# A change to a kernel

A Trainium2 kernel in Tile. Each change is traced through the code before it is run; then its result is given, and at the end why.

## The inputs

From the reference program:

~~~python
D_MODEL = 1024
BATCH = 1
SEQ = 1024
DEPTH = 1
N_MEM = 256
D_MIX = D_MODEL
POOL_WIDTH = D_MIX // 2
POOL_WINDOWS = (2, 4, 8, 16)
POOL_GROUPS = len(POOL_WINDOWS)
POOL_GROUP_DIM = POOL_WIDTH // POOL_GROUPS
SGU_WIDTH = D_MIX - POOL_WIDTH
SGU_HEADS = 4
SGU_HEAD_DIM = SGU_WIDTH // SGU_HEADS
CHUNK = 128
D_IN_PROJ = POOL_WIDTH + 2 * SGU_WIDTH
XATTN_HEADS = 4
XATTN_HEAD_DIM = D_MODEL // XATTN_HEADS
D_FF = 2816
CONV_WIDTH = 3
EPS = 1e-6
kernel_name = "hybrid_pool_sgu_memxattn_convffn"
_drawn_inputs = setup_inputs
def setup_inputs(seed: int = 0) -> dict:
    key = jax.random.key(seed)
    ks = jax.random.split(key, 24)
    f32 = jnp.float32
    n = lambda k, shape, s: (jax.random.normal(k, shape, f32) * s)
    gain = lambda k, shape: 1.0 + 0.05 * jax.random.normal(k, shape, f32)
    L = DEPTH
    return {
        "x": jax.random.normal(ks[0], (BATCH, SEQ, D_MODEL), f32),
        "mem": jax.random.normal(ks[1], (BATCH, N_MEM, D_MODEL), f32),
        "norm_mix_g": gain(ks[2], (L, D_MODEL)),
        "w_in": n(ks[3], (L, D_MODEL, D_IN_PROJ), D_MODEL ** -0.5),
        "pool_w": n(ks[4], (L, POOL_GROUPS, POOL_GROUP_DIM, POOL_GROUP_DIM), POOL_GROUP_DIM ** -0.5),
        "pool_scale": 1.0 + 0.1 * jax.random.normal(ks[5], (L, POOL_WIDTH), f32),
        "sgu_g": gain(ks[6], (L, SGU_WIDTH)),
        "sgu_w": n(ks[7], (L, SGU_HEADS, CHUNK, CHUNK), CHUNK ** -0.5),
        "sgu_b": 1.0 + 0.05 * jax.random.normal(ks[8], (L, SGU_HEADS, CHUNK), f32),
        "w_out": n(ks[9], (L, D_MIX, D_MODEL), D_MIX ** -0.5),
        "norm_xattn_g": gain(ks[10], (L, D_MODEL)),
        "mem_norm_g": gain(ks[11], (L, D_MODEL)),
        "wq": n(ks[12], (L, D_MODEL, D_MODEL), D_MODEL ** -0.5),
        "wk": n(ks[13], (L, D_MODEL, D_MODEL), D_MODEL ** -0.5),
        "wv": n(ks[14], (L, D_MODEL, D_MODEL), D_MODEL ** -0.5),
        "wo": n(ks[15], (L, D_MODEL, D_MODEL), D_MODEL ** -0.5),
        "norm_ffn_g": gain(ks[16], (L, D_MODEL)),
        "w_up": n(ks[17], (L, D_MODEL, 2 * D_FF), D_MODEL ** -0.5),
        "conv_w": n(ks[18], (L, CONV_WIDTH, 2 * D_FF), CONV_WIDTH ** -0.5),
        "conv_b": n(ks[19], (L, 2 * D_FF), 0.02),
        "w_down": n(ks[20], (L, D_FF, D_MODEL), D_FF ** -0.5),
        "final_norm_g": gain(ks[21], (D_MODEL,)),
    }
def setup_inputs(seed=0):
    import zlib
    import numpy as np
    out = dict(_drawn_inputs(seed))
    spreads = {}
    factors = {'sgu_g': 4.086,
     'sgu_b': 3.144,
     'norm_xattn_g': 8.0,
     'mem_norm_g': 8.0,
     'conv_b': 27.457,
     'norm_ffn_g': 8.0}
    for name, (base, spread) in spreads.items():
        noise = np.random.default_rng([zlib.crc32(name.encode()), seed]).standard_normal(out[name].shape)
        drawn = base * np.exp(spread * noise) if base else spread * noise
        out[name] = __import__('jax').numpy.asarray(drawn.astype(out[name].dtype))
    for name, factor in factors.items():
        out[name] = (out[name] * factor).astype(out[name].dtype)
    return out
~~~

## The kernel

This version passes the check below. Parts that the changes do not touch are left out, as marked.

~~~python
from contextlib import ExitStack
import concourse.bass as bass
import concourse.tile as tile
from concourse import mybir
from concourse.masks import make_identity
from concourse._compat import with_exitstack
F32 = mybir.dt.float32
F32R = mybir.dt.float32r
AF = mybir.ActivationFunctionType
ALU = mybir.AluOpType
AX = mybir.AxisListType
ET = mybir.EngineType
P = 128
D = 1024
S = 1024
M = 256
NT = S // P
KT = D // P
DFF = 2816
NF = DFF // P
EPS = 1e-6
WINDOWS = (2, 4, 8, 16)
NPAR = 8 * 4 + 4 + 4 + 44 * 4
@with_exitstack
def kernel_body(ctx: ExitStack, tc: tile.TileContext, a, out: bass.AP):
    nc = tc.nc
    pool = ctx.enter_context(tc.tile_pool(name="sb", bufs=1))
    ps_attn = ExitStack()
    psum = ps_attn.enter_context(
        tc.tile_pool(name="ps", bufs=2, space=bass.MemoryType.PSUM, reuse_waits="tile")
    )
    dram = ctx.enter_context(tc.tile_pool(name="dram", bufs=1, space=bass.MemoryType.DRAM))
    ctx.enter_context(tc.manual_schedule(engines={ET.PE, ET.SP}))
    slot = {}
    hslot = {}
    res = [pool.tile([P, D], F32, name=f"res{i}") for i in range(NT)]
    rawb = [pool.tile([P, 1024], F32, name=f"raw{i}") for i in range(2)]
    wb = [pool.tile([P, 1024], F32R, name=f"wb{i}") for i in range(4)]
    tb = [None] * 4
    def renew(i, dt):
        slot[i] = pool.tile([P, 2048], dt, tag=f"slot{i}", name=f"slot{i}")
    def renew_half(i, h, dt):
        hslot[i, h] = pool.tile([P, 1024], dt, tag=f"h{i}_{h}", name=f"h{i}_{h}")
    def renew_temp(i, dt):
        tb[i] = pool.tile([P, 1024], dt, tag=f"tb{i}", name=f"tb{i}")
    def renew_misc(dt):
        return pool.tile([P, 1024], dt, tag="misc", name="misc")
    def half(i, h):
        if i in slot:
            return slot[i][:, h * 1024 : (h + 1) * 1024]
        return hslot[i, h]
    def quarter(s, k):
        return half(s, k % 4 // 2)[:, k % 2 * 512 : k % 2 * 512 + 512]
    for i in range(16):
        if i == 7 or i > 11:
            for h in range(2):
                renew_half(i, h, F32R if i == 7 else F32)
        else:
            renew(i, F32R)
    for i in range(4):
        renew_temp(i, F32)
    misc = renew_misc(F32R)
    ident = pool.tile([P, P], F32, name="ident")
    ones = pool.tile([P, P], F32, name="ones")
    par = pool.tile([P, NPAR], F32, name="par")
    small = pool.tile([P, 192], F32, name="small")
    keep = pool.tile([P, 32], F32, name="keep")
    mhalf = pool.tile([P, 1], F32, name="mhalf")
    inv = pool.tile([P, 16], F32, name="inv")
    def f32(ap):
        return ap.bitcast(F32)
    def big():
        return psum.tile([P, 1024], F32, tag="big", name="big")
    def sm():
        return psum.tile([P, 512], F32, tag="sm", name="sm", bufs=4)
# ... lines 76 to 80 left out
    def tiny(n=1):
        if nsmall[0] + n > 192:
            nsmall[0] = 0
        i = nsmall[0]
        nsmall[0] += n
        return small[:, i : i + n]
    raws = [list(rawb)]
    nraw = [0]
    def raw():
        r = raws[0][nraw[0] % len(raws[0])]
        nraw[0] += 1
        return r
    nw = [0]
    def wpair():
        i = nw[0] % 2
        nw[0] += 1
        return wb[2 * i], wb[2 * i + 1]
    nt = [0]
    trange = [[0, 1, 2, 3]]
    def temp():
        t = tb[trange[0][nt[0] % len(trange[0])]]
        nt[0] += 1
        return t
    def mm(o, l, r, start, stop, more=False):
        i = nc.tensor.matmul(o, l, r, start=start, stop=stop, skip_group_check=more)
    def mm3(o, lh, ll, rh, rl, start, stop, more=False):
        mm(o, lh, rh, start, False, more)
        mm(o, lh, rl, False, False, more)
        mm(o, ll, rh, False, stop, more)
    def transpose(o, i_):
        i = nc.tensor.transpose(o, i_, ident)
    copied = [None]
    def split(src, hi, lo, scale=None):
        if scale is None:
            copied[0] = nc.scalar.copy(hi, src)
            nc.vector.tensor_tensor(lo, src, f32(hi), ALU.subtract)
        else:
            nc.scalar.activation(hi, src, AF.Copy, scale=scale)
            nc.vector.scalar_tensor_tensor(lo, src, scale, f32(hi), ALU.mult, ALU.subtract)
    def load(dst, src):
        nc.sync.dma_start(dst, src)
    def rstd_row(src, r, junk=None):
        ss, v = tiny(), tiny()
        nc.scalar.activation(temp() if junk is None else junk, src, AF.Square, accum_out=ss)
        nc.vector.tensor_scalar(v, ss, 1.0 / D, EPS, ALU.mult, ALU.add)
        nc.gpsimd.tensor_tensor(r, v, mhalf, ALU.pow)
        return r
    def stream(src_ap, k, parts=1):
        r = raw()
        load(r.rearrange("p (k n) -> p k n", k=k), src_ap)
        hi, lo = wpair()
        with tc.high_priority():
            for q in range(parts):
                c = slice(q * 1024 // parts, (q + 1) * 1024 // parts)
                split(r[:, c], hi[:, c], lo[:, c])
        return (hi.rearrange("p (k n) -> p k n", k=k), lo.rearrange("p (k n) -> p k n", k=k))
    nc.vector.memset(mhalf, -0.5)
# ... lines 138 to 145 left out
    def xT(t, k):
        v = lambda s: quarter(s, k)
        return v(4 * t + k // 4), v(4 * t + 2 + k // 4)
    vw = lambda k: tuple(slot[s + k // 4].rearrange("p (k n) -> p k n", k=4)[:, k % 4] for s in (8, 10))
    raws[0] = [half(s, h) for s in (12, 13, 14, 15) for h in (0, 1)] + list(rawb)
    def xload(t, kp):
        r = raw().rearrange("p (k n) -> p k n", k=2)
        load(r, a["xT"][t, kp])
        return r
    def xsplit(t, kp, r):
        for j in range(2):
            k = 2 * kp + j
            hi, lo = xT(t, k)
            split(r[:, j], hi, lo, pg1[:, k : k + 1])
    rx, rv = [], []
    for kp in range(4):
        r, q = (raw().rearrange("p (k n) -> p k n", k=2) for _ in range(2))
        for j in (0, 1) if kp < 2 else (slice(0, 2),):
# ... lines 164 to 166 left out
            load(q[:, j], a["w_v"][kp][:, j])
        rx.append(r)
        rv.append(q)
    load(par[:, 24:NPAR], a["params"][:, 24:NPAR])
    for i in range(4):
        load(res[i], a["x"][i])
    rxb = [xload(1, 0), xload(1, 1)]
    for kp in range(4):
        for j in range(2):
            k = 2 * kp + j
            split(rx[kp][:, j], *xT(0, k), pg1[:, k : k + 1])
            split(rv[kp][:, j], *vw(k))
    rxb += [xload(1, 2), xload(1, 3)]
    for i in range(4, 8):
# ... lines 181 to 184 left out
    for k in range(KT):
        wh, wl = vw(k)
        xh, xl = xT(0, k)
        for t in range(4):
            c = slice(t * P, (t + 1) * P)
            mm3(vps[t], xh[:, c], xl[:, c], wh, wl, k == 0, k == KT - 1)
    rstd1 = [rstd_row(res[i], keep[:, i : i + 1]) for i in range(4)]
    for kp in range(4):
# ... lines 193 to 195 left out
    def v_norm(i, ps):
        nc.scalar.activation(vn[i], ps, AF.Gelu, scale=rstd1[i])
        st, mv, vr, rs = tiny(6), tiny(2), tiny(), tiny()
        nc.vector.bn_stats(st, vn[i])
        nc.vector.bn_aggr(mv, st)
        nc.vector.tensor_scalar(vr, mv[:, 1:2], EPS, None, ALU.add)
        nc.gpsimd.tensor_tensor(rs, vr, mhalf, ALU.pow)
        nc.vector.tensor_scalar(vn[i], vn[i], mv[:, 0:1], rs, ALU.subtract, ALU.mult)
    for i in range(4):
        v_norm(i, vps[i])
    sgw = half(14, 0)[:, 0:512].rearrange("p (h t) -> p h t", h=4)
    sgb = half(14, 0)[:, 512:1024]
    load(sgw, a["sgu_w"])
    load(sgb, a["sgu_b"].broadcast_to([P, 512]))
# ... lines 210 to 212 left out
    for i in range(4, 8, 2):
        b = big()
        for j in range(2):
            c = slice((i + j - 4) * P, (i + j - 3) * P)
            for k in range(KT):
                xh, xl = xT(1, k)
                mm3(b[:, j * 512 : (j + 1) * 512], xh[:, c], xl[:, c], *vw(k), k == 0, k == KT - 1)
        for j in range(2):
            v_norm(i + j, b[:, j * 512 : (j + 1) * 512])
    wf = [[[dram.tile([P, 1024], F32, tag=f"wf{k}_{cc}_{x}", name=f"wf{k}_{cc}_{x}") for x in range(2)]
           for cc in range(2)] for k in range(7)]
    nform = [0]
    def form_load(cc):
        for j in range(2):
            for n in range(2):
                load(res[2 * j + n].rearrange("p (k n) -> p k n", k=2), a["w_out"][n, 2 + cc if j == 0 else cc])
    def make_form(f, s, hi, lo):
# ... lines 230 to 237 left out
        elif s == 6:
            minus(f22, f22, f12)
        split((f11, f12, f12, f21, f21, f22, f22)[s], hi, lo)
        return (0, 1, 2, 5, 3, 6, 4)[s]
    def form(cc, s):
        o = 4 + 2 * (nform[0] % 2)
        nform[0] += 1
        hi, lo = (res[o + x].bitcast(F32R) for x in range(2))
        return wf[make_form(res[:4], s, hi, lo)][cc], hi, lo
    def form_store(place, hi, lo):
        nc.sync.dma_start(place[0], f32(hi))
        nc.sync.dma_start(place[1], f32(lo))
    pu_raw = []
    def pu_load(m):
        if m < 8:
            r = raw()
            load(r.rearrange("p (k n) -> p k n", k=8), a["w_pu"][m])
            pu_raw.append(r)
    def in_proj(m):
        pu_load(m + 1)
        r = pu_raw[m]
        hi, lo = wpair()
        with tc.high_priority():
            for q in range(2):
                c = slice(q * 512, (q + 1) * 512)
                split(r[:, c], hi[:, c], lo[:, c])
        wh, wl = (x.rearrange("p (k n) -> p k n", k=8) for x in (hi, lo))
        b = big()
        for t in range(2):
            for k in range(KT):
                xh, xl = xT(t, k)
                mm3(b[:, t * 512 : (t + 1) * 512], wh[:, k], wl[:, k], xh, xl, k == 0, k == KT - 1)
        return b
    for i in range(8, 12):
        renew(i, F32)
    Ay = lambda j, cc: slot[8 + 2 * j + cc].rearrange("p (c n) -> p c n", c=2)
    plan = [(cc, s) for cc in (1, 0) for s in range(7)]
    made = []
    def form_steps(n):
        for _ in range(n):
            if len(made) == 2 or (made and not plan):
                form_store(*made.pop(0))
            if plan:
                if plan[0][1] == 0:
                    form_load(plan[0][0])
                made.append(form(*plan.pop(0)))
    plw = misc.rearrange("p (s g d) -> p s g d", s=2, g=4)
    pl = half(15, 0)[:, :512]
    load(pl, a["pool_w"])
    split(pl, misc[:, :512], misc[:, 512:])
    pu_load(0)
    trange[0] = [1, 2, 3]
# ... lines 290 to 321 left out
    for i in (14, 15):
        for h in range(2):
            renew_half(i, h, F32R)
    def window(g, b):
        win = WINDOWS[g]
        p = tb[1]
        nc.vector.tensor_tensor(p, b, R, ALU.mult)
        src, w, n = p, 1, 0
        bufs = [half(12, g % 2), half(13, g % 2)]
        while w < win:
            dst = bufs[n % 2]
# ... lines 333 to 338 left out
        nc.vector.scalar_tensor_tensor(src[:, e:], src[:, e:], 1.0 / win, p[:, e:], ALU.mult, ALU.subtract)
        split(src, tb[2], tb[3])
    def pool_out(g):
        b = big()
        for t in range(2):
            c = slice(t * 512, (t + 1) * 512)
            mm3(b[:, c], plw[:, 0, g], plw[:, 1, g], tb[2][:, c], tb[3][:, c], True, True)
        nc.scalar.activation(Ay(1, g // 2)[:, g % 2], b, AF.Copy, scale=pps[:, g : g + 1])
# ... lines 347 to 356 left out
    def add_res(i, n, ps):
        r = res[i][:, n * 512 : (n + 1) * 512]
        nc.vector.tensor_tensor(r, r, ps, ALU.add)
    four = lambda x: x.rearrange("p (c n) -> p c n", c=2)
    halves = lambda i: [half(i, h) for h in range(2)]
    class Seven:
        outs = ([(0, 0)], [(1, 1)], [(1, 0)], [(1, 0)], [(1, 1)], [(0, 0)], [(0, 1)])
        def __init__(self, part, forms, order, a_set, b_set, last=(5, 6)):
            self.part, self.forms, self.a_set, self.b_set = part, forms, a_set, b_set
            self.steps = [(k, cc) for k in (0, 1, 2, 3, 4, *last) for cc in order]
            self.in_val = (1, 3, 5) if last[0] == 5 else (1, 3)
            self.ops = {}
            self.bank = self.val = None
        def operands(self, d):
            if d >= 14:
                return
            k, cc = self.steps[d]
            B = self.b_set(d)
            for x in range(2):
                load(f32(B[x]), self.forms[k][cc][x])
            A = self.a_set(d)
            j, t = ((0, 0), (0, 1), (0, 1), (1, 1), (0, 0), (1, 0), (0, 1))[k]
            split(self.part(j, t, cc), four(A[0]), four(A[1]))
            self.ops[d] = [four(x) for x in (*A, *B)]
        def sums(self, d):
# ... lines 382 to 393 left out
        def evict(self, k, i):
            for t, n in self.outs[k]:
                add_res(4 * t + i, n, (self.val if k in self.in_val else self.bank)[i])
        def multiply(self, d, rows=range(4)):
            k, cc = self.steps[d]
            ah, al, bh, bl = self.ops[d]
            fresh = k in (0, 1, 5)
            for i in rows:
                cols = slice(i * P, (i + 1) * P)
                o = (self.val if k in self.in_val else self.bank)[i]
                for c in range(2):
                    first, last = d % 2 == 0 and c == 0, d % 2 == 1 and c == 1
                    mm3(o, ah[:, c, cols], al[:, c, cols], bh[:, c], bl[:, c], fresh and first, last, not fresh)
        def evict_step(self, d):
            if d >= 2:
                for i in (0, 1) if d % 2 == 0 else (2, 3):
                    self.evict(self.steps[d][0] - 1, i)
    def wide():
        v = [big(), big()]
        return [v[i // 2][:, i % 2 * 512 : i % 2 * 512 + 512] for i in range(4)]
# ... lines 414 to 433 left out
    def mem_split(q, r):
        for j in range(4):
            k = 4 * q + j
            split(r[:, j], memT[0][:, k], memT[1][:, k], pgm[:, k : k + 1])
    mem_diag = []
    def mem_row():
        b = big()
        for q in range(2):
            mm(b[:, q * P : (q + 1) * P], ones, mem_diag[q], True, True)
        nc.vector.tensor_copy(Rm, b[:, :256])
    rstd2 = {}
    def token_rstd(i):
        rstd2[i] = rstd_row(res[i], keep[:, 16 + i : 17 + i])
    mem_raw = []
    mem_first = []
    for d in range(14):
# ... lines 450 to 461 left out
        if d == 5:
            nc.vector.tensor_scalar(pg2s, pg2, 1.0 / 16, None, ALU.mult)
            for q in range(2):
                mem_raw.append(raw().rearrange("p (k m) -> p k m", k=4))
                load(mem_raw[q], a["memT"][:, 4 * q : 4 * q + 4])
        if d in (7, 8):
            mem_split(d - 7, mem_raw[d - 7])
            mem_raw.append(raw())
            load(mem_raw[-1], a["mem"][d - 7])
        if d in (9, 10):
# ... lines 472 to 477 left out
        if d in (11, 12):
            mem_first.append(stream(a["wk"][d - 11], 8))
        if d == 11:
            for q in range(2):
                mem_diag.append(misc[:, 256 + q * P : 256 + (q + 1) * P])
                nc.vector.tensor_scalar(mem_diag[q], ident, keep[:, 8 + q : 9 + q], None, ALU.mult)
        if d in (12, 13):
# ... lines 485 to 492 left out
    for i in range(8, 12):
        renew(i, F32R)
    for i in (12, 13):
        for h in range(2):
            renew_half(i, h, F32R)
    def mem_proj(w, dst):
        for q in range(4):
# ... lines 500 to 511 left out
            t = t.rearrange("p (j m) -> p j m", j=2)
            split(t, dst[0][:, 2 * q : 2 * q + 2], dst[1][:, 2 * q : 2 * q + 2])
    mem_proj(a["wk"], kT)
    mem_proj(a["wv"], vT)
    bf = [[dram.tile([P, 1024], F32, tag=f"bf{j}_{n}", name=f"bf{j}_{n}") for n in range(2)] for j in range(2)]
    wfa = [[[dram.tile([P, 1024], F32, tag=f"wfa{k}_{cc}_{x}", name=f"wfa{k}_{cc}_{x}") for x in range(2)]
            for cc in range(2)] for k in range(7)]
    renew(6, F32)
    for h in range(2):
        renew_half(7, h, F32)
    heads = [(n, h) for h in (1, 3, 0, 2) for n in range(2)]
    wo_raw = []
    def wo_load():
        if len(wo_raw) < len(heads):
            n, h = heads[len(wo_raw)]
            wo_raw.append(raw())
            load(wo_raw[-1].rearrange("p (k n) -> p k n", k=2), a["wo"][n, h])
    for _ in range(3):
        wo_load()
    def B_head(i):
# ... lines 532 to 534 left out
        with tc.high_priority():
            split(wo_raw[i], hi, lo)
        wh, wl = (w.rearrange("p (k n) -> p k n", k=2) for w in (hi, lo))
        f = half(6 + h // 2, n)
        for mt in range(2):
            b = sm()
# ... lines 541 to 549 left out
    def form_a(cc, s):
        quarters = [half(6 + j, n) for j in range(2) for n in range(2)]
        if (cc, s) == (1, 0):
            for q in range(4):
                load(quarters[q], bf[q // 2][q % 2])
        hi, lo = halves(4 + nform[0] % 2)
        nform[0] += 1
        return wfa[make_form(quarters, s, hi, lo)][cc], hi, lo
    def form_steps_a(n):
        for _ in range(n):
            if len(made) == 2 or (made and not plan_a):
                form_store(*made.pop(0))
            if plan_a:
                made.append(form_a(*plan_a.pop(0)))
    def turn(src, hi, lo):
        for q in range(2):
            b = sm()
            for j in range(4):
                k = 4 * q + j
                transpose(b[:, j * P : (j + 1) * P], src[:, k * P : (k + 1) * P])
            b = b.rearrange("p (k t) -> p k t", k=4)
            split(b, hi[:, 4 * q : 4 * q + 4], lo[:, 4 * q : 4 * q + 4])
    x2 = {}
    def x2_turn(i):
        t = temp()
        nc.vector.tensor_scalar(t, res[i], rstd2[i], None, ALU.mult)
        hi, lo = wpair()
        x2[i] = tuple(w.rearrange("p (k t) -> p k t", k=8) for w in (hi, lo))
        turn(t, *x2[i])
    def streams_done():
        x2_turn(0)
        raws[0] = list(rawb)
        nraw[0] = 0
        trange[0] = [0, 1, 2, 3]
    Aw = lambda dt: (half(8 + dt // 2, dt % 2), half(12 + dt // 2, dt % 2))
    for dt in range(KT):
        if dt == KT - 1:
            streams_done()
        wh, wl = stream(a["wqT"][dt], 8, 2)
        if dt % 2:
            bs = [sm(), sm()]
        else:
            b = big()
            bs = [b[:, :512], b[:, 512:]]
        for h in range(4):
            for j in range(2):
                k = 2 * h + j
                o = bs[h // 2][:, h % 2 * M : (h % 2 + 1) * M]
                mm3(o, wh[:, k], wl[:, k], kT[0][:, k], kT[1][:, k], j == 0, j == 1)
        if dt % 2:
            for q in range(2):
                split(bs[q], *(x[:, q * 512 : (q + 1) * 512] for x in Aw(dt)), pg2s[:, dt : dt + 1])
        else:
            split(b, *Aw(dt), pg2s[:, dt : dt + 1])
    pr = {}
    def scores(i):
        b = big()
        xh, xl = x2.pop(i)
        for n in range(2):
            c = slice(n * 512, (n + 1) * 512)
            for k in range(KT):
                ah, al = Aw(k)
                mm3(b[:, c], xh[:, k], xl[:, k], ah[:, c], al[:, c], k == 0, k == KT - 1)
        nm, sums, rc = tiny(4), tiny(4), tiny(4)
        nc.vector.tensor_reduce(nm, b.rearrange("p (h m) -> p h m", h=4), AX.X, ALU.max, negate=True)
        p = temp()
        for h in range(4):
            c = slice(h * M, (h + 1) * M)
            nc.scalar.activation(p[:, c], b[:, c], AF.Exp, bias=nm[:, h : h + 1], accum_out=sums[:, h : h + 1])
        nc.vector.reciprocal(rc, sums)
        p3 = p.rearrange("p (h m) -> p h m", h=4)
        nc.vector.tensor_tensor(
            p3, p3, rc.rearrange("p (h o) -> p h o", o=1).broadcast_to([P, 4, M]), ALU.mult
        )
        pr[i] = p
    for i in range(4):
        renew(i, F32)
    Pp = lambda j, cc: slot[2 * j + cc].rearrange("p (c n) -> p c n", c=2)
    def p_turn(i):
        src = pr.pop(i)
        for q in range(2):
            b = sm()
            for j in range(4):
                k = 4 * q + j
                transpose(b[:, j * P : (j + 1) * P], src[:, k * P : (k + 1) * P])
            b = b.rearrange("p (k t) -> p k t", k=4)
            for cc in range(2):
                nc.scalar.copy(Pp(q, cc)[:, :, i * P : (i + 1) * P], b[:, 2 * cc : 2 * cc + 2])
    nw[0] += 1
    x2_turn(1)
    for i in range(8):
        scores(i)
        form_steps_a(2)
        if i + 2 < 8:
            x2_turn(i + 2)
        if 1 <= i < 7:
            p_turn(i - 1)
    form_steps_a(2)
    p_turn(6)
    blk = {"B11": (0, 1), "B21": (2, 3), "B12": (4, 10), "B22": (5, 11),
           "T1": (14, 15), "T2": (8, 9), "T3": (12, 13), "T4": (6, 10)}
    def xb(name, k):
        return tuple(quarter(s, k) for s in blk[name])
    g3 = misc
    load(g3, a["g3"].broadcast_to([P, D]))
    trange[0] = [0, 1, 2, 3]
    xs = {}
    def norm3_a(i):
        t, ss, v, r = temp(), tiny(), tiny(), keep[:, i : i + 1]
        nc.scalar.activation(t, res[i], AF.Square, accum_out=ss)
        xs[i] = t, ss, v, r
    def norm3_b(i):
        t, ss, v, r = xs[i]
        nc.vector.tensor_scalar(v, ss, 1.0 / D, EPS, ALU.mult, ALU.add)
        nc.gpsimd.tensor_tensor(r, v, mhalf, ALU.pow)
    def norm3_c(i):
        t, ss, v, r = xs[i]
        nc.vector.scalar_tensor_tensor(t, res[i], r, g3, ALU.mult, ALU.mult)
    def x3_turn(i):
        src = xs.pop(i)[0]
        c = slice((i % 4) * P, (i % 4 + 1) * P)
        turned = []
        for q in range(2):
            b = sm()
            for j in range(4):
                k = 4 * q + j
                transpose(b[:, j * P : (j + 1) * P], src[:, k * P : (k + 1) * P])
            turned.append(b.rearrange("p (k t) -> p k t", k=4))
        for q, b in enumerate(turned):
            split(b, *(slot[s].rearrange("p (k n) -> p k n", k=4)[:, :, c] for s in blk[f"B{q + 1}{i // 4 + 1}"]))
        for q, b in enumerate(turned):
            s = (8 if i > 3 else 6) + q
            if s in slot:
                nc.scalar.copy(slot[s].rearrange("p (k n) -> p k n", k=4)[:, :, c], b)
            else:
                for h in range(2):
                    whole = half(s, h).rearrange("p (k n) -> p k n", k=2)
                    nc.scalar.copy(whole[:, :, c], b[:, 2 * h : 2 * h + 2])
    NC = NF // 2
    ring = [rawb[0][:, :512], rawb[0][:, 512:], rawb[1][:, :512], rawb[1][:, 512:], misc[:, :512]]
    rA11, rA21, rA22, rA12, rS1 = ring
    def hl(t):
        return t[:, :512], t[:, 512:]
    def blk4(ap):
        return ap.rearrange("p (k f) -> p k f", k=4)
    def load_pair(kind, c):
        f0, f1 = (kind * NF + 2 * c + j for j in range(2))
        load(blk4(rA11), a["w_up"][f0, :, 0:4])
        load(blk4(rA21), a["w_up"][f1, :, 0:4])
        load(blk4(rA22), a["w_up"][f1, :, 4:8])
        load(blk4(rA12), a["w_up"][f0, :, 4:8])
    def first_weights(kind):
        parts = wb if kind else halves(14) + halves(15)
        for r, w in zip((rA11, rA12, rA21, rA22), parts):
            split(r, *hl(w))
        return parts
    in_order = ExitStack()
    in_order.enter_context(tc.manual_schedule(engines={ET.DVE, ET.Activation}))
    A_sets = [None, 12, 8, 9, 12, 8, 9, 12, 8, 9, 12, 6, 0, 12]
    B_sets = [4, 13, 10, 11, 13, 10, 11, 13, 10, 11, 13, 7, 1, 13]
    att = Seven(
        lambda j, t, cc: Pp(j, cc)[:, :, t * 512 : (t + 1) * 512],
        wfa,
        (0, 1),
        lambda d: wb[2:] if d == 0 else halves(A_sets[d]),
        lambda d: halves(4) if d == 0 else halves(B_sets[d]),
        (6, 5),
    )
    att.operands(0)
    att.operands(1)
    att.bank = wide()
    wparts = {}
    for d in range(14):
        if d == 0:
            load_pair(1, 0)
            att.multiply(0)
            p_turn(7)
            att.sums(2)
            att.operands(2)
            att.sums(3)
            continue
        if d == 2:
            att.val = [sm() for _ in range(4)]
        if d == 9:
            renew(6, F32R)
            for h in range(2):
                renew_half(7, h, F32R)
        if d == 10:
            renew(0, F32R)
            renew(1, F32R)
            for i in (8, 9):
                renew(i, F32)
        if d < 10:
            att.operands(d + 2)
            att.sums(d + 3)
            att.multiply(d)
            att.evict_step(d)
        if d == 2:
            wparts[1] = first_weights(1)
            load_pair(0, 0)
        if d == 5:
            wparts[0] = first_weights(0)
        if d == 9:
            for i in range(4):
                att.evict(4, i)
                norm3_a(4 + i)
        if d == 10:
            for i in (4, 5):
                norm3_b(i)
                norm3_c(i)
            att.operands(12)
            norm3_b(6)
            norm3_b(7)
            att.multiply(10)
        if d == 11:
            x3_turn(4)
            norm3_c(6)
            att.multiply(11, (0, 1))
            att.evict(6, 0)
            att.evict(6, 1)
            x3_turn(5)
            att.multiply(11, (2, 3))
            att.evict(6, 2)
            att.evict(6, 3)
            att.operands(13)
            norm3_c(7)
        if d == 12:
            att.multiply(12, (0, 1))
            x3_turn(6)
            att.multiply(12, (2, 3))
            x3_turn(7)
        if d == 13:
            load_pair(0, 1)
            att.multiply(13)
    for i in range(4):
        att.evict(5, i)
        norm3_a(i)
    for i in range(4):
        renew(i, F32R)
    renew(6, F32)
    for h in range(2):
        renew_half(7, h, F32)
    ps_attn.close()
    psum = ctx.enter_context(
        tc.tile_pool(name="ps2", bufs=4, space=bass.MemoryType.PSUM, reuse_waits="tile")
    )
    bank = [psum.tile([P, 512], F32, tag=f"bank{q}", name=f"bank{q}", bufs=1) for q in range(4)]
    act = [[dram.tile([P, 1024], F32, tag=f"act{c}_{j}", name=f"act{c}_{j}") for j in range(2)] for c in range(NC)]
    def product(o, w, name, start=True, stop=True, more=False):
        wh, wl = (blk4(x) for x in hl(w))
        for k in range(4):
            xh, xl = xb(name, k)
            mm3(o, wh[:, k], wl[:, k], xh, xl, start and k == 0, stop and k == 3, more)
    H = [[tb[0], tb[1]], [tb[2], tb[3]]]
    ntv = [0]
    def conv_sum(kind, c, j):
        h, f = H[kind][j], kind * NF + 2 * c + j
        w = lambda q: pconv[:, f, q : q + 1]
        o = half(4, ntv[0] % 2)
        ntv[0] += 1
        stt = nc.vector.scalar_tensor_tensor
        nc.scalar.activation(o, h, AF.Identity, bias=w(3), scale=w(2))
        stt(o[:, 1:], h[:, : S - 1], w(1), o[:, 1:], ALU.mult, ALU.add)
        stt(o[:, 2:], h[:, : S - 2], w(0), o[:, 2:], ALU.mult, ALU.add)
        return o
    def conv_gate(kind, c, j, o):
        sg = half(7, j)
        if kind == 0:
            nc.scalar.activation(sg, o, AF.Silu)
        else:
            nc.vector.tensor_tensor(sg, sg, o, ALU.mult)
            nc.sync.dma_start(act[c][j], sg)
    def conv(kind, c, j):
        conv_gate(kind, c, j, conv_sum(kind, c, j))
    todo = [(kind, c, q) for c in range(1, NC) for kind in range(2) for q in range(7)]
    ready = {}
    nprep = [0]
    def prepare():
        if nprep[0] >= len(todo):
            return
        kind, c, q = todo[nprep[0]]
        w = wb[nprep[0] % 4]
        ready[kind, c, q] = w
        nprep[0] += 1
        sub = lambda o, x, y: nc.vector.tensor_tensor(o, x, y, ALU.subtract)
        with tc.high_priority():
            if q == 0 and (kind, c) != (0, 1):
                load_pair(kind, c)
            split((rA11, rA12, rA11, rA21, rS1, rA22, rA12)[q], *hl(w))
            if q == 0:
                nc.vector.tensor_tensor(rS1, rA21, rA22, ALU.add)
                sub(rA21, rA11, rA21)
                sub(rA11, rS1, rA11)
            if q == 1:
                sub(rA12, rA12, rA11)
    def pair(kind, c, after=None):
        X, Z, Y, V = val if kind else bank
        (c11, c12), (c21, c22) = (hl(H[kind][j]) for j in range(2))
        add = lambda o, x: nc.vector.tensor_tensor(o, o, x, ALU.add)
        def go(q, o, xname, start=True):
            product(o, ready.pop((kind, c, q)), xname, start, True, not start)
            prepare()
            if after is not None:
                after(q)
        go(0, X, "B11")
        nc.scalar.copy(c11, X)
        go(1, Z, "B21")
        add(c11, Z)
        go(2, X, "T2", False)
        nc.scalar.copy(c21, X)
        go(3, Y, "T3")
        add(c21, Y)
        go(4, X, "T1", False)
        nc.scalar.copy(c22, X)
        add(c22, Y)
        go(5, V, "T4")
        add(c21, V)
        conv(kind, c, 1)
        go(6, X, "B22", False)
        nc.scalar.copy(c12, X)
        conv(kind, c, 0)
    tt = nc.vector.tensor_tensor
    def plain(o, t, wa, wc):
        product(o, wa, f"B1{t + 1}", True, False)
        product(o, wc, f"B2{t + 1}", False)
    w11, w21, w12, w22 = (halves(i) for i in (6, 7, 8, 9))
    def xh(name, h):
        return tuple(half(s, h) for s in blk[name])
    (v11, v12, v21, v22), (g11, g12, g21, g22) = wparts[1], wparts[0]
    both = range(2)
    for h in both:
        tt(w22[h], w22[h], w12[h], ALU.subtract)
    for i in range(4):
        norm3_b(i)
        norm3_c(i)
    plain(bank[0], 1, v11, v12)
    plain(bank[1], 1, v21, v22)
    x3_turn(0)
    x3_turn(1)
    for h in both:
        split(w22[h], *xh("T3", h))
    plain(bank[2], 1, g11, g12)
    x3_turn(2)
    x3_turn(3)
    plain(bank[3], 1, g21, g22)
    for kind in (1, 0):
        for j in both:
            nc.scalar.copy(hl(H[kind][j])[1], bank[2 * (1 - kind) + j])
    renew(4, F32)
    val = [sm() for _ in range(4)]
    for h in both:
        tt(w12[h], w12[h], w11[h], ALU.subtract)
        tt(w11[h], w11[h], w22[h], ALU.add)
        tt(w21[h], w21[h], w11[h], ALU.subtract)
    plain(val[0], 0, g11, g12)
    nc.scalar.copy(hl(H[0][0])[0], val[0])
    plain(val[1], 0, g21, g22)
    nc.scalar.copy(hl(H[0][1])[0], val[1])
    sums0 = [conv_sum(0, 0, 0)]
    for h in both:
        split(w12[h], *xh("T1", h))
    plain(val[2], 0, v11, v12)
    prepare()
    prepare()
    renew(8, F32R)
    renew(9, F32R)
    for h in both:
        split(w11[h], *xh("T2", h))
    sums0.append(conv_sum(0, 0, 1))
    plain(val[3], 0, v21, v22)
    prepare()
    renew(6, F32R)
    for h in both:
        split(w21[h], *xh("T4", h))
    for j in both:
        nc.scalar.copy(hl(H[1][j])[0], val[2 + j])
        renew_half(7, j, F32)
    in_order.close()
    for j in both:
        conv_gate(0, 0, j, sums0[j])
    for j in both:
        conv(1, 0, j)
    big_tags = [0, 1, 2, 3, 8, 9, 6, 10, 5, 11, 4]
    small_tags = [(12, 0), (12, 1), (13, 0), (13, 1), (14, 0), (14, 1), (15, 0), (15, 1), (7, 0), (7, 1), None]
    G = [None] * NC
    U = [None] * NC
    def A(c, t, j):
        return act[c][j][:, t * 512 : (t + 1) * 512]
    def B(c, j, n):
        return a["w_down"][2 * c + j, :, n * 512 : (n + 1) * 512]
    def load_first(c):
        renew(big_tags[c], F32)
        G[c] = slot[big_tags[c]].rearrange("p (q n) -> p q n", q=4)
        load(G[c][:, 0], A(c, 0, 0))
        load(G[c][:, 1], B(c, 0, 0))
    def load_second(c):
        if small_tags[c] is None:
            u = renew_misc(F32)
        else:
            renew_half(*small_tags[c], F32)
            u = hslot[small_tags[c]]
        U[c] = u.rearrange("p (q n) -> p q n", q=2)
        load(U[c][:, 0], A(c, 1, 0))
        load(U[c][:, 1], B(c, 0, 1))
        load(G[c][:, 3], B(c, 1, 1))
    def load_third(c):
        load(G[c][:, 2], A(c, 1, 1))
    sets = [(tb, 0), (wb, 0), (wb, 2)] * 2 + [(tb, 2)]
    sets += [(tb, 0), (wb, 0), (wb, 2), (tb, 2)] * 18
    renewed = set()
    def operands(t, *srcs):
        bufs, i = sets[t]
        if bufs is tb and i not in renewed:
            renewed.add(i)
            renew_temp(i, F32R)
            renew_temp(i + 1, F32R)
        hi, lo = bufs[i], bufs[i + 1]
        if len(srcs) == 1:
            v = lambda x: x.rearrange("p (q n) -> p q n", q=2)
            split(srcs[0], v(hi), v(lo))
        else:
            for q in range(2):
                split(srcs[q], hi[:, q * 512 : (q + 1) * 512], lo[:, q * 512 : (q + 1) * 512])
        return hi, lo
    def multiply(o, w, i, start, stop, more):
        hi, lo = w
        cols = slice(i * P, (i + 1) * P)
        mm3(o, hi[:, cols], lo[:, cols], hi[:, 512:], lo[:, 512:], start, stop, more)
    sub = lambda o, x, y: nc.vector.tensor_tensor(o, x, y, ALU.subtract)
    none = lambda c: None
    def sum7(c):
        sub(U[c], U[c], G[c][:, 0::3])
    def sum6(c):
        tt(U[c][:, 0], G[c][:, 2], U[c][:, 0], ALU.add)
        sub(U[c][:, 1], G[c][:, 1], U[c][:, 1])
        load(G[c][:, 1], B(c, 1, 0))
    def sum4(c):
        sub(G[c][:, 1], G[c][:, 1], U[c][:, 1])
    def sum5(c):
        load(G[c][:, 2], A(c, 0, 1))
        tt(G[c][:, 0], G[c][:, 0], U[c][:, 0], ALU.add)
        sub(G[c][:, 1], G[c][:, 3], U[c][:, 1])
        load(U[c][:, 1], B(c, 1, 0))
    def sum3(c):
        sub(G[c][:, 2], G[c][:, 2], U[c][:, 0])
    products = [
        (none, lambda c: (G[c][:, 0:2],), bank, True, [(0, 0)]),
        (sum7, lambda c: (U[c],), val, True, [(1, 1)]),
        (sum6, lambda c: (U[c],), bank, False, [(1, 0)]),
        (sum4, lambda c: (G[c][:, 2], G[c][:, 1]), val, False, [(1, 0)]),
        (sum5, lambda c: (G[c][:, 0:2],), bank, False, [(1, 1)]),
        (none, lambda c: (G[c][:, 2], U[c][:, 1]), val, True, [(0, 0)]),
        (sum3, lambda c: (G[c][:, 2:4],), bank, False, []),
    ]
    STEPS = 7 * NC
    AHEAD, SUMS = 3, 5
    ops = {}
    later = {t: [] for t in range(STEPS + 1)}
    def at(t, f, *args):
        later[t].append((f, args))
    def prepare_step(t):
        if t < STEPS:
            k, c = divmod(t, NC)
            ops[t] = operands(t, *products[k][1](c))
    def sum_step(t):
        if t < STEPS:
            k, c = divmod(t, NC)
            products[k][0](c)
    def step(t):
        k, c = divmod(t, NC)
        banks, fresh = products[k][2:4]
        w = ops.pop(t)
        for i in range(4):
            multiply(banks[i], w, i, fresh and c == 0, c == NC - 1, not fresh)
        for f, args in later[t]:
            f(*args)
    gF = rawb[0]
    sums = {}
    early = {}
    small_of = {}
    def free(c):
        return slot[big_tags[c]][:, :1024]
    def square(i):
        small_of[i] = tiny(), tiny(), tiny()
        nc.scalar.activation(free(i - 4), res[i], AF.Square, accum_out=small_of[i][0])
    def power(i):
        ss, v, rs = small_of[i]
        nc.vector.tensor_scalar(v, ss, 1.0 / D, EPS, ALU.mult, ALU.add)
        nc.gpsimd.tensor_tensor(rs, v, mhalf, ALU.pow)
    def scaled(i):
        o = free(i - 4)
        nc.vector.scalar_tensor_tensor(o, res[i], small_of[i][2], gF, ALU.mult, ALU.mult)
        nc.sync.dma_start(out[i * P : (i + 1) * P], o)
    def seed(i):
        tt(bank[i], bank[i], res[i][:, 512:], ALU.add)
    def first_half(i):
        c = slice(0, 512)
        ss = tiny()
        early[i] = free(8 + i // 2)[:, i % 2 * 512 : i % 2 * 512 + 512]
        nc.scalar.activation(free(4 + i)[:, c], res[i][:, c], AF.Square, accum_out=ss)
        tt(early[i], res[i][:, c], gF[:, c], ALU.mult)
        sums[i] = tiny()
        nc.vector.tensor_scalar(sums[i], ss, D * EPS, None, ALU.add)
    tail = {}
    def last_square(i):
        v, ss, rs = tail[i] = tiny(), tiny(), tiny()
        nc.scalar.activation(free(4 + i)[:, 512:], bank[i], AF.Square, accum_out=ss)
        nc.vector.tensor_scalar(v, ss, sums[i], 1.0 / D, ALU.add, ALU.mult)
        nc.gpsimd.tensor_tensor(rs, v, mhalf, ALU.pow)
    def last_scale(i):
        o, rs = free(4 + i), tail[i][2]
        c = slice(512, D)
        nc.scalar.activation(o[:, :512], early[i], AF.Copy, scale=rs)
        nc.vector.scalar_tensor_tensor(o[:, c], bank[i], rs, gF[:, c], ALU.mult, ALU.mult)
        for q in (1, 0):
            cq = slice(q * 512, (q + 1) * 512)
            nc.sync.dma_start(out[i * P : (i + 1) * P, cq], o[:, cq])
    at(2, load_first, 10)
    at(2, load_second, 10)
    for c in range(3, 10):
        at(c - 3, load_second, c)
    for c in range(NC):
        at(c + 8, load_third, c)
    at(20, load, gF, a["gF"].broadcast_to([P, D]))
    for k in range(6):
        for i in range(4):
            for t, n in products[k][4]:
                at((k + 1) * NC + i, add_res, 4 * t + i, n, products[k][2][i])
    for i in range(4):
        at(57 + 2 * i, square, 4 + i)
        at(58 + 2 * i, power, 4 + i)
        at(59 + 2 * i, scaled, 4 + i)
        at(59 + i, seed, i)
        at(67 + i, first_half, i)
    for c in range(1, NC):
        pair(0, c)
        if c < NC - 1:
            pair(1, c)
    ctx.enter_context(tc.manual_schedule(engines={ET.DVE, ET.Activation}))
    c10 = NC - 1
    X, Z, Y, V = val
    (c11, c12), (c21, c22) = (hl(H[1][j]) for j in range(2))
    def go(q, o, xname, start=True):
        product(o, ready.pop((1, c10, q)), xname, start, True, not start)
        prepare()
    def add(o, x):
        tt(o, o, x, ALU.add)
    def conv_parts(j):
        h, f = H[1][j], NF + 2 * c10 + j
        w = lambda q: pconv[:, f, q : q + 1]
        o = half(4, j)
        stt = nc.vector.scalar_tensor_tensor
        sg = half(7, j)
        def shift():
            nc.scalar.activation(o, h, AF.Identity, bias=w(3), scale=w(2))
        def taps():
            stt(o[:, 1:], h[:, : S - 1], w(1), o[:, 1:], ALU.mult, ALU.add)
            stt(o[:, 2:], h[:, : S - 2], w(0), o[:, 2:], ALU.mult, ALU.add)
        def gate():
            tt(sg, sg, o, ALU.mult)
            nc.sync.dma_start(act[c10][j], sg)
        return shift, taps, gate
    shift0, taps0, gate0 = conv_parts(0)
    shift1, taps1, gate1 = conv_parts(1)
    go(0, X, "B11")
    load_first(0)
    load_first(1)
    nc.scalar.copy(c11, X)
    go(1, Z, "B21")
    load_first(2)
    load_first(3)
    add(c11, Z)
    go(2, X, "T2", False)
    load_first(4)
    load_first(5)
    nc.scalar.copy(c21, X)
    go(3, Y, "T3")
    for c in range(3):
        load_second(c)
    add(c21, Y)
    prepare_step(0)
    go(4, X, "T1", False)
    nc.scalar.copy(c22, X)
    add(c22, Y)
    prepare_step(1)
    go(5, V, "T4")
    load_first(6)
    load_first(7)
    add(c21, V)
    shift1()
    taps1()
    go(6, X, "B22", False)
    load_first(8)
    load_first(9)
    nc.scalar.copy(c12, X)
    prepare_step(2)
    gate1()
    shift0()
    for t in range(STEPS - 3):
        reuse = sets[t + AHEAD] == sets[t]
        if t == 1:
            taps0()
        if reuse:
            step(t)
        prepare_step(t + AHEAD)
        if t == 1:
            gate0()
        sum_step(t + SUMS)
        if not reuse:
            step(t)
    for i in range(4):
        for t in range(STEPS - 3, STEPS):
            multiply(bank[i], ops[t], i, False, t == STEPS - 1, True)
        last_square(i)
        if i:
            last_scale(i - 1)
    last_scale(3)
def _layout(x, mem, norm_mix_g, w_in, pool_w, pool_scale, sgu_g, sgu_w, sgu_b, w_out, norm_xattn_g, mem_norm_g,
            wq, wk, wv, wo, norm_ffn_g, w_up, conv_w, conv_b, w_down, final_norm_g):
    import numpy as np
    col = lambda v: np.asarray(v).reshape(-1, P).T
    w_in, conv_w, conv_b = (np.asarray(v)[0] for v in (w_in, conv_w, conv_b))
    x, mem = np.asarray(x)[0], np.asarray(mem)[0]
    cols = lambda w: w.reshape(8, P, -1, P).transpose(2, 1, 0, 3)
    w_p = cols(w_in[:, :512])
    conv = np.stack([conv_w[0], conv_w[1], conv_w[2], conv_b], axis=-1)
    g2 = col(norm_xattn_g[0])
    return {
        "params": np.concatenate(
            [col(norm_mix_g[0]), col(mem_norm_g[0]), g2, g2, col(sgu_g[0]), col(pool_scale[0]),
             conv.reshape(44, P, 4).transpose(1, 0, 2).reshape(P, 176)], axis=1),
        "x": x.reshape(8, P, D),
        "xT": x.T.reshape(4, 2, P, 2, 512).transpose(3, 0, 2, 1, 4),
        "w_v": w_in[:, 1024:].reshape(4, 2, P, 512).transpose(0, 2, 1, 3),
        "w_pu": np.concatenate([cols(w_in[:, 512:1024]), w_p[::-1]], axis=0),
        "pool_w": np.asarray(pool_w)[0].transpose(1, 0, 2).reshape(P, 512),
        "sgu_w": np.asarray(sgu_w)[0].transpose(2, 0, 1),
        "sgu_b": np.asarray(sgu_b)[0].reshape(1, 512),
        "w_out": np.asarray(w_out)[0].reshape(4, 2, P, 2, 512).transpose(3, 0, 2, 1, 4),
        "memT": mem.T.reshape(8, P, M).transpose(1, 0, 2),
        "mem": mem.reshape(2, P, D),
        "wk": cols(np.asarray(wk)[0]),
        "wv": cols(np.asarray(wv)[0]),
        "wqT": cols(np.asarray(wq)[0].T),
        "wo": np.asarray(wo)[0].reshape(4, 2, P, 2, 512).transpose(3, 0, 2, 1, 4),
        "g3": np.asarray(norm_ffn_g)[0].reshape(1, D),
# ... lines 1196 to 1199 left out
def kernel(**inputs):
# ... lines 1201 to 1206 left out
    for name, v in _layout(**inputs).items():
        v = _np.ascontiguousarray(v)
        arrays[f"in_{name}_dram"] = v
        aps[name] = nc.dram_tensor(f"in_{name}_dram", v.shape, mybir.dt.from_np(v.dtype), kind="ExternalInput").ap()
    out = nc.dram_tensor("out_0_dram", (S, D), F32, kind="ExternalOutput").ap()
# ... lines 1212 to 1216 left out
~~~

## The check

Each version is built for the chip and then run in the instruction-level simulator with its race detector on. The run must end, and the outputs must be finite and agree with the reference within bounds. A version can fail by a data race, a semaphore race, a deadlock, NaN or inf, wrong values, a read of memory that it has not written, or a refusal by the build. The simulator fills memory that was never written with NaN and refuses most reads of bytes that still belong to an earlier tile. Tile gives a tile its slot at its first write; tiles of one tag take their slots in the order in which the code first writes them, while other ready work may be reordered; a deadlock over slots is found when the kernel is built.

## Change 1, to the kernel above

~~~diff
--- before.py
+++ after.py
@@ -647,7 +647,7 @@
     form_steps_a(2)
     p_turn(6)
     blk = {"B11": (0, 1), "B21": (2, 3), "B12": (4, 10), "B22": (5, 11),
-           "T1": (14, 15), "T2": (8, 9), "T3": (12, 13), "T4": (6, 10)}
+           "T1": (9, 10), "T2": (4, 8), "T3": (12, 13), "T4": (6, 14)}
     def xb(name, k):
         return tuple(quarter(s, k) for s in blk[name])
     g3 = misc
@@ -805,7 +805,7 @@
     def conv_sum(kind, c, j):
         h, f = H[kind][j], kind * NF + 2 * c + j
         w = lambda q: pconv[:, f, q : q + 1]
-        o = half(4, ntv[0] % 2)
+        o = half(15, ntv[0] % 2)
         ntv[0] += 1
         stt = nc.vector.scalar_tensor_tensor
         nc.scalar.activation(o, h, AF.Identity, bias=w(3), scale=w(2))
@@ -895,32 +895,33 @@
     for kind in (1, 0):
         for j in both:
             nc.scalar.copy(hl(H[kind][j])[1], bank[2 * (1 - kind) + j])
-    renew(4, F32)
     val = [sm() for _ in range(4)]
     for h in both:
         tt(w12[h], w12[h], w11[h], ALU.subtract)
+    renew(9, F32R)
+    for h in both:
+        split(w12[h], *xh("T1", h))
         tt(w11[h], w11[h], w22[h], ALU.add)
         tt(w21[h], w21[h], w11[h], ALU.subtract)
+    renew(8, F32R)
+    for h in both:
+        split(w11[h], *xh("T2", h))
     plain(val[0], 0, g11, g12)
     nc.scalar.copy(hl(H[0][0])[0], val[0])
     plain(val[1], 0, g21, g22)
     nc.scalar.copy(hl(H[0][1])[0], val[1])
+    for j in both:
+        renew_half(15, j, F32)
     sums0 = [conv_sum(0, 0, 0)]
+    renew(6, F32R)
     for h in both:
-        split(w12[h], *xh("T1", h))
+        split(w21[h], *xh("T4", h))
+    sums0.append(conv_sum(0, 0, 1))
     plain(val[2], 0, v11, v12)
     prepare()
     prepare()
-    renew(8, F32R)
-    renew(9, F32R)
-    for h in both:
-        split(w11[h], *xh("T2", h))
-    sums0.append(conv_sum(0, 0, 1))
     plain(val[3], 0, v21, v22)
     prepare()
-    renew(6, F32R)
-    for h in both:
-        split(w21[h], *xh("T4", h))
     for j in both:
         nc.scalar.copy(hl(H[1][j])[0], val[2 + j])
         renew_half(7, j, F32)
@@ -929,7 +930,7 @@
         conv_gate(0, 0, j, sums0[j])
     for j in both:
         conv(1, 0, j)
-    big_tags = [0, 1, 2, 3, 8, 9, 6, 10, 5, 11, 4]
+    big_tags = [0, 1, 2, 3, 4, 8, 9, 10, 6, 5, 11]
     small_tags = [(12, 0), (12, 1), (13, 0), (13, 1), (14, 0), (14, 1), (15, 0), (15, 1), (7, 0), (7, 1), None]
     G = [None] * NC
     U = [None] * NC
@@ -1097,7 +1098,7 @@
     def conv_parts(j):
         h, f = H[1][j], NF + 2 * c10 + j
         w = lambda q: pconv[:, f, q : q + 1]
-        o = half(4, j)
+        o = half(15, j)
         stt = nc.vector.scalar_tensor_tensor
         sg = half(7, j)
         def shift():
~~~

### Trace

1. The hunks in order.
 - `blk`: T1 moves from (14, 15) to (9, 10), T2 from (8, 9) to (4, 8), T4 lo from 10 to 14.
 - `conv_sum`: output moves from slot 4 halves to half(15, n).
 - Preparation stretch: `renew(4, F32)` goes; `renew(9, F32R)` and the T1 split move up between the w12 subtraction and the w11/w21 sums; `renew(8)` and the T2 split precede `plain(val[0])`; `renew_half(15, j, F32)` is new; `renew(6)` and the T4 split move before the second `conv_sum`.
 - `big_tags`: order becomes 0, 1, 2, 3, 4, 8, 9, 10, 6, 5, 11.
 - `conv_parts`: `o` becomes half(15, j).

2. What slots 6 to 9 hold. `w11, w21, w12, w22 = (halves(i) for i in (6, 7, 8, 9))` takes views of the tiles current at that point. For slot 9 that is the F32 tile made at d == 10 by `for i in (8, 9): renew(i, F32)`, filled by `x3_turn(4..7)`. So `w22` names the old tile of tag slot9 for good; a later `renew(9, F32R)` changes only `slot[9]`, not `w22`. Pool `sb` has `bufs=1`, so tag slot9 has one slot.

3. T3 first. `tt(w22[h], w22[h], w12[h], ALU.subtract)` then `split(w22[h], *xh("T3", h))` write (12, 13), both unchanged. Those come before the new renewal and are fine.

4. The moved T1 split. After both `tt(w12[h], w12[h], w11[h], ALU.subtract)`, the code runs `renew(9, F32R)`, then for h = 0 and 1 `split(w12[h], *xh("T1", h))`. With T1 = (9, 10) and h = 0, `hi` is the first half of the new slot 9 tile and `lo` the first half of slot 10. In `split`, `nc.scalar.copy(hi, src)` on Activation is the first write of the new slot9 tile, so it is the instruction that must obtain the slot.

5. Question: is the old slot 9 tile finished by then? The diff context directly below, in the same loop body, is `tt(w11[h], w11[h], w22[h], ALU.add)`. It reads `w22`, the old tile. Trip h = 0 reads its first half after the split, trip h = 1 its second half. A tile's release depends on all its accessors, so the old tile is freed only after both of these adds have run on VectorE.

6. Question: can the adds go ahead of the split? As data, they could: they do not depend on T1. But `in_order.enter_context(tc.manual_schedule(engines={ET.DVE, ET.Activation}))` is open until `in_order.close()`, further down, so VectorE keeps the code order. That order is: subtract w12[0], subtract w12[1], then the split's `nc.vector.tensor_tensor(lo, src, f32(hi), ALU.subtract)` for h = 0, then the add for h = 0, and so on. The split's subtraction reads `hi`, which the Activation copy must write first.

7. The chain closes on itself. The Activation copy for h = 0 needs the slot; the slot needs the old tile's release; the release needs the adds with `w22[0]` and `w22[1]`; both stand on VectorE behind a subtraction that needs the copy. Nothing else writes `hi`. In the earlier order all adds came before `renew(9, F32R)`, so the cycle was absent. This is a wait for ever, on every schedule.

8. T2 and T4. At `renew(8, F32R)`, `w12` (old slot 8) has its last reader, the T1 split, already behind it. T2 hi lands in the existing slot 4 tile, whose B12 use ended with the four `plain(bank[...], 1, ...)` calls. `renew(6, F32R)` follows the last reader of `w11`, the T2 split. T4 lo in 14 overwrites g11 and g12, last read by `plain(val[0], 0, g11, g12)`, which precedes it. These orders hold.

9. Convolution output. `renew_half(15, j, F32)` follows `plain(val[1], 0, g21, g22)`, the last reader of halves 15; `ACTIVATE` is then the first writer of each new half. Nothing there closes a loop.

10. Later refills. `load_first(4)` and `load_first(5)` reuse tags 4 and 8 after `go(2, X, "T2", False)`; tags 9 and 10 come after `go(5, ...)`, past T1; tags 6 and 5 come after `go(6, ...)`, past T4 and B22. Half (15, 0) is renewed at step 3, after `gate0` at t == 1, and (15, 1) at step 4. These orders are consistent.

11. Weighing. One fault stands: the renewed slot 9 is written while its old tile still has readers behind that write on the ordered VectorE. It needs no particular timing, and comes before any value could be wrong. The verdict rests on the code's order and the release after all accessors. Forecast: a deadlock over slot9, most likely found at the build.

Verdict before the run: it deadlocks (chance of passing: 3 in 100).

### Result

The version deadlocked.

~~~text
DeadlockException: Deadlock detected!
Tile slot9_4164 (needed by I-4165, InstTensorCopy from kernel.py::115) is waiting for a slot of tag 'slot9' (without tag= or offset=, a tile's tag is its name) of pool 'sb' (bufs=1); all of that tag's slots are held by slot9_3738.
If the tiles on a line above must be live at the same time, raise bufs= for their tag or give some of them another tag.
  line 1213, in kernel: with _tile.TileContext(nc) as tc:
~~~

## Trying a fix

Step 7 found this fault: slot9_4164 is the `renew(9, F32R)` tile, I-4165 (`InstTensorCopy`) its first write, the T1 copy in `split`, and slot9_3738 the old tile behind `w22`. The repair puts both `w22` adds before that copy; no other printed renewal shows the slip.

~~~diff
--- before.py
+++ after.py
@@ -899,9 +899,9 @@
     for h in both:
         tt(w12[h], w12[h], w11[h], ALU.subtract)
+        tt(w11[h], w11[h], w22[h], ALU.add)
+        tt(w21[h], w21[h], w11[h], ALU.subtract)
     renew(9, F32R)
     for h in both:
         split(w12[h], *xh("T1", h))
-        tt(w11[h], w11[h], w22[h], ALU.add)
-        tt(w21[h], w21[h], w11[h], ALU.subtract)
     renew(8, F32R)
     for h in both:
~~~

Both readers of `w22` now stand before the T1 split on VectorE, so the old slot 9 tile can be released without it. The sums keep their values, since each half still subtracts `w11` from `w12` before `w11` changes. T1 still precedes `renew(8, F32R)`. No space is added. The remaining risk is a second fault in the moved tags or the new use of halves 15, which the build stop may have hidden; their printed orders look consistent. Chance of passing: 88 in 100.

The patched version passed the check.

The run confirms that with both `w22` adds ahead of `renew(9, F32R)` the build completes and the outputs pass; the patched version was not run on a chip. The patch cures the fault for the check and keeps every placement of change 1. It gives up a little of the earlier T1 split, which now stands behind the sums on VectorE. `tt(w21[h], w21[h], w11[h], ALU.subtract)` touches no slot 9 tile and could have stayed in the T1 loop.

## Why change 1 failed

The rule is one slot per tag with `bufs=1`, and a release only after every accessor, under an engine order held fixed by `in_order`. It comes from the message, the code and the way Tile releases a tile. Before change 1, `renew(9, F32R)` stood after the whole loop of sums, so every read of `w22` came before the first write of the new tile.

On a chip. The build stops while the instructions are being ordered, so no program exists and nothing reaches a chip.

The trace in hindsight. Step 7 decided it, and steps 2, 5 and 6, which supply its parts, hold. The message confirms the tag, the `bufs=1` and the waiting copy.

Recounted: small tag (15, 0) is index 6 and so step 3, (15, 1) is index 7 and so step 4, as step 10 has it. Step 8 leaves out that T1 lo overwrites the B12 part in slot 10; the `plain(bank[...], 1, ...)` calls precede it. The deadlocked build tested nothing in steps 8 to 10; the patched version, which keeps those placements, shows no fault in them under the check. No second fault showed.

To carry over. When a change moves a tile's renewal and first write earlier under a fixed engine order, with one slot per tag, look for every later read or write through an old view of that tag, including views bound under another name, and ask whether that access stands behind an instruction that needs the new tile.
